# A change to a kernel

A Trainium2 kernel in raw Bass. Each change is traced through the code before it is run; then its result is given, and at the end why.

## The inputs

From the reference program:

~~~python
D_MODEL = 1024
BATCH = 1
SEQ = 256
DEPTH = 1
CHUNK = 64
Q_BLOCK = 128
N_MEM = 256
EPS = 1e-6
HG_HEADS = 4
HG_DK = 128
HG_DV = 128
HG_WIDTH = HG_HEADS * HG_DK
FOX_HEADS = 8
FOX_DH = 64
FOX_WIDTH = FOX_HEADS * FOX_DH
MEM_HEADS = 4
MEM_DH = 128
MEM_WIDTH = MEM_HEADS * MEM_DH
N_BRANCH = 3
D_FF = 2816
CONV_W = 3
IN_SPLITS = (HG_WIDTH, HG_WIDTH, HG_WIDTH, HG_WIDTH,
             FOX_WIDTH, FOX_WIDTH, FOX_WIDTH, FOX_HEADS,
             MEM_WIDTH, N_BRANCH * D_MODEL)
IN_COLS = 4 * HG_WIDTH + 3 * FOX_WIDTH + FOX_HEADS + MEM_WIDTH + N_BRANCH * D_MODEL
HEAD_DIM = 64
N_DIFF_HEADS = (D_MODEL // 2) // (2 * HEAD_DIM)
N_DIL_HEADS = (D_MODEL // 2) // HEAD_DIM
DIFF_WIDTH = N_DIFF_HEADS * 2 * HEAD_DIM
DIL_WIDTH = N_DIL_HEADS * HEAD_DIM
MIX_WIDTH = DIFF_WIDTH + DIL_WIDTH
D_FF_2 = 256 * ((8 * D_MODEL // 3 + 255) // 256)
DILATED_CONFIGS = ((128, 1), (512, 4), (2048, 16))
NUM_BUCKETS = 32
MAX_DISTANCE = 2048
_drawn_inputs = setup_inputs
def setup_inputs(seed=0):
    out = dict(first_inputs(seed))
    for name, value in second_inputs(seed + 1).items():
        if name != "x":
            out[name + "_2"] = value
    return out
def setup_inputs(seed=0):
    import zlib
    import numpy as np
    out = dict(_drawn_inputs(seed))
    spreads = {}
    factors = {'norm_mix_g': 3.459,
     'norm_mem_g': 8.0,
     'hgrn_lb_logits': 8.0,
     'hgrn_norm_g': 6.749,
     'fox_f_bias': 3.678,
     'fox_q_norm_g': 8.0,
     'fox_k_norm_g': 8.0,
     'mem_q_norm_g': 8.0,
     'mem_k_norm_g': 8.0,
     'norm_ffn_g': 11.135,
     'ffn_conv_b': 15.35,
     'ffn1_norm_2': 10.194,
     'lambda_q1_2': 200.0,
     'lambda_k2_2': 200.0,
     'ffn2_norm_2': 30.248,
     'mix_norm_2': 8.0,
     'lambda_k1_2': 64.0,
     'lambda_q2_2': 3.655,
     'subln_gain_2': 64.0,
     'rel_bias_2': 24.784}
    for name, (base, spread) in spreads.items():
        noise = np.random.default_rng([zlib.crc32(name.encode()), seed]).standard_normal(out[name].shape)
        drawn = base * np.exp(spread * noise) if base else spread * noise
        out[name] = __import__('jax').numpy.asarray(drawn.astype(out[name].dtype))
    for name, factor in factors.items():
        out[name] = (out[name] * factor).astype(out[name].dtype)
    return out
~~~

## The kernel

This version passes the check below. Parts that the changes do not touch are left out, as marked.

~~~python
import concourse.bass as bass
from concourse import mybir
from concourse.alu_op_type import AluOpType as ALU
from contextlib import ExitStack
F32 = mybir.dt.float32
F32R = mybir.dt.float32r
U8 = mybir.dt.uint8
I32 = mybir.dt.int32
ACT = mybir.ActivationFunctionType
AXX = mybir.AxisListType.X
EPS = 1e-6
ROOT = 1024 ** -0.5
# ... lines 13 to 15 left out
LEVELS = [[(b, 32, a, 32 - a) for b in range(0, 128, 32)] for a in HALVES[:5]] + [
    [(b, 32, 32, 32) for b in (0, 64)], [(0, 64, 64, 64)]]
C_ID, C_TRI, C_CM, C_FS = 0, 128, 256, 512
ROWS = {"cw": 0, "cb": 66, "lb": 88, "fq": 96, "fk": 97, "mq": 98, "mk": 99, "hg": 100, "sub": 101}
NROWS = 102
# ... lines 21 to 27 stand in the diff
MAPS2 = [("diff", h, j) for h in range(4) for j in (0, 1)] + [("dil", h) for h in range(8)]
OBANK = {("diff", 0): 6, ("diff", 1): 7, ("diff", 2): 6, ("diff", 3): 7}
class Banks:
    def __init__(self, *banks):
        self.banks, self.n = banks, 0
    def take(self):
        self.n += 1
        return self.banks[(self.n - 1) % len(self.banks)]
class Tiles:
    def __init__(self):
        self.at, self.full, self.free = {}, [0] * 8, [0] * 8
    def take(self, key, b, full=True):
        before = self.free[b]
        self.full[b] += full
        self.free[b] += 1
        self.at[key] = (b, self.full[b], self.free[b])
        return before
class Count:
    def __init__(self, sem):
        self.sem, self.n = sem, 0
    def next(self):
        self.n += 1
        return self.sem, 1
    def now(self):
        return self.sem, self.n
def ffn_plan(f, wa, a0, wv, v0, wd):
    seq = []
    for j in range(12):
        if j < 11:
            seq += [(("up", f, j, 0), cols(wa, a0 + 256 * j)), (("up", f, j, 1), cols(wv, v0 + 256 * j))]
# ... lines 58 to 60 left out
def cols(w, a, n=256):
    return w[0][:, a:a + n]
def block(w, r, nr, a, n):
    return w[0][r:r + nr, a:a + n]
def wide_units(k, w):
    return [(("wo", k, c, r), block(w, 512 * r, 512, 512 * c, 512)) for c in (1, 0) for r in (0, 1)]
def row_halves(name, w, a):
# ... lines 68 to 77 stand in the diff
    for u in range(2):
        plan += [((name, u), cols(w_in, a + 256 * u)) for name, a in (("fq", 2048), ("fk", 2560), ("fv", 3072))]
    plan += [(("mq", u), cols(w_in, 3592 + 256 * u)) for u in range(2)]
    branches = [[(("br", bi, u), block(I[name], 0, 512, 512 * u, 512)) for u in range(2)]
                for bi, name in enumerate(("w_br_hgrn", "w_br_fox", "w_br_mem"))]
    plan += branches[0][:1]
    plan += [(("mk", u), cols(I["mem_kv_w"], 256 * u)) for u in range(2)]
    plan += row_halves("mv", I["mem_kv_w"], 512)
    plan += branches[0][1:] + branches[1] + branches[2]
    plan += wide_units(1, I["w_out"])
# ... lines 88 to 95 left out
def v3(x):
    return x.rearrange("p (t n) -> p t n", t=2)
def heads(x, n):
    return x.rearrange("p (h d) -> p h d", h=n)
def build(nc, plan, I, out):
    ctx = ExitStack()
    with ctx:
        def sb(name, n, dt=F32, parts=128):
            return ctx.enter_context(nc.sbuf_tensor(name, [parts, n], dt))
        def sem(name):
# ... lines 106 to 113 stand in the diff
        X, Hn = sb("X", 2048), sb("Hn", 2048)
        XT = sb("XT", 2048)
        BIGT = sb("BIGT", 6144)
        HG = sb("HG", 5 * 1024)
        Am, Ax = sb("Am", 1024), sb("Ax", 512)
        Iv, Sg, Vt, Vm = sb("Iv", 1024), sb("Sg", 1024), sb("Vt", 1024), sb("Vm", 1024)
# ... lines 120 to 135 stand in the diff
        w1_in = [sem(f"w1_in{p}") for p in range(2)]
# ... lines 137 to 142 stand in the diff
        ps_free = [sem(f"ps_free{b}") for b in range(8)]
        w_hi, w_lo, turn_hi, down_done, half_done = (sem(n) for n in ("w_hi", "w_lo", "turn_hi", "down_done", "half_done"))
        turn_lo_half = sem("turn_lo_half")
        rstd_made, diag_made, ones_set = (sem(n) for n in ("rstd_made", "diag_made", "ones_set"))
        sq_made = sem("sq_made")
        a_seq, v_seq, p_seq = sem("a_seq"), sem("v_seq"), sem("p_seq")
        f_sig, q_sig, q_made, g_sig, g_made = (sem(n) for n in ("f_sig", "q_sig", "q_made", "g_sig", "g_made"))
        am_clear, near_placed = sem("am_clear"), sem("near_placed")
        lb_sub, lb_exp, steps_set = sem("lb_sub"), sem("lb_exp"), sem("steps_set")
        lam_mul, lam_sum, lam_exp, lam_made = (sem(n) for n in ("lam_mul", "lam_sum", "lam_exp", "lam_made"))
        f_made, k_made, f_ln = (sem(n) for n in ("f_made", "k_made", "f_ln"))
        dec_sub, dec_exp, dec_mul = (sem(n) for n in ("dec_sub", "dec_exp", "dec_mul"))
        ch_sub, ch_exp, ch_mul = (sem(n) for n in ("ch_sub", "ch_exp", "ch_mul"))
        ho_sq, ho_sum, ho_rs, ya_made = (sem(n) for n in ("ho_sq", "ho_sum", "ho_rs", "ya_made"))
        lg_neg, lg_abs, lg_exp, lg_one, lg_ln, lf_made = (
            sem(n) for n in ("lg_neg", "lg_abs", "lg_exp", "lg_one", "lg_ln", "lf_made"))
        fk_made, fq_made = (sem(n) for n in ("fk_made", "fq_made"))
        lf_clear = sem("lf_clear")
        mem_sq, mem_rs, gate_sig = (sem(n) for n in ("mem_sq", "mem_rs", "gate_sig"))
        h_sq, h_sum, h_made = (sem(n) for n in ("h_sq", "h_sum", "h_made"))
        guard, pv_done, comb_made, share_made = sem("guard"), sem("pv_done"), sem("comb_made"), sem("share_made")
        bias_neg, bias_made = sem("bias_neg"), sem("bias_made")
        oa_sq, oa_sum, oa_done, sub_made = (sem(n) for n in ("oa_sq", "oa_sum", "oa_done", "sub_made"))
        mrg_fox, mrg_all, m_hi = (sem(n) for n in ("mrg_fox", "mrg_all", "m_hi"))
        cross_made, up_made, act_made = (sem(n) for n in ("cross_made", "up_made", "act_made"))
        cv_in, cv_out, ff_act, ff_y, y_hi, y_lo = (sem(n) for n in ("cv_in", "cv_out", "ff_act", "ff_y", "y_hi", "y_lo"))
        fin_sq, fin_hn, fin_rs, fin_a, fin_v = (sem(n) for n in ("fin_sq", "fin_hn", "fin_rs", "fin_a", "fin_v"))
        fin_pre, fin_root = sem("fin_pre"), sem("fin_root")
        ident = C[:, C_ID:C_ID + 128]
        tri = C[:, C_TRI:C_TRI + 128]
        cm = C[:, C_CM:C_CM + 256]
        fsel = C[:, C_FS:C_FS + 18]
        def col(name, i=0):
            return VT[:, ROWS[name] + i:ROWS[name] + i + 1]
        Q, K, G, E0, E1 = (HG[:, 1024 * j:1024 * j + 1024] for j in range(5))
        E = (E0, E1)
        Qf, Kf = (Q, Iv[:, :]), (K, Vm[:, :])
# ... lines 180 to 186 stand in the diff
        lam4, lamp = Ax[:, 0:256], Ax[:, 256:384]
        final_gain = Q
        scratch_p, scratch_v = (small(16), small(16)), (small(16), small(16))
        stat = [(small(4), small(2)) for _ in range(5)]
# ... lines 191 to 195 left out
        ffx, ffa = small(16), small(16)
# ... lines 197 to 210 left out
        U = {key: i for i, (key, _) in enumerate(plan)}
        NU = len(plan)
        tiles = Tiles()
        at = tiles.at
        unit_end = {}
        turn_no, first_half = {}, {}
        half_count = [0]
        def full(key):
            return ps_full[at[key][0]], at[key][1]
        def free(key):
            return ps_free[at[key][0]], at[key][2]
        def emptied(key):
            return ps_free[at[key][0]], 1
        def gate_unit(u):
            return U[("gate", u // 2), u % 2]
        def raw_ready(i):
            return raw_in[i % NR], 16 * (i // NR)
        def width(i):
            return plan[i][1]
# ... lines 230 to 240 stand in the diff
            t = ps[:, 512 * at[key][0]:512 * at[key][0] + 1024].rearrange("p (m s n) -> p m s n", m=2, s=2)
            return t[:, :, 0, :], t[:, :, 1, :]
        def up_no(key):
            return 22 * key[1] + 2 * key[2] + key[3]
# ... lines 245 to 252 left out
        def turned(a, i):
            return PT[i % 2] if a == 0 else PT[i // 2 % 2] if i < 8 else PT2[i % 6]
# ... lines 255 to 262 left out
        def gain_col(g, k):
            return GT[:, 8 * g + k:8 * g + k + 1]
# ... lines 265 to 274 left out
        def pe_program(pe):
            W, T = Banks(0, 1), Banks(2, 3, 4, 5)
            WF, UP = Banks(0, 1, 6, 7), Banks(0, 6)
            def take(key, b, filled=True):
                before = tiles.take(key, b, filled)
                if before:
                    pe.wait_ge(ps_free[b], before)
                return bank[b]
            def weights(i):
                pe.wait_ge(w_lo, i + 1)
# ... lines 285 to 300 left out
            def weight_left(i, n, o):
                s = i % NS
                return (lambda k: wh[s][:, k * n + o:k * n + o + 128], lambda k: wl[s][:, k * n + o:k * n + o + 128])
# ... lines 304 to 314 left out
            def rows_out(key, banks, mid=None):
                i, b = U[key], banks.take()
                t = take(key, b)
                weights(i)
                for m in range(2):
                    ins = three(t[:, m * 256:m * 256 + 256], weight_left(i, 256, m * 128), right(hT_at),
                                EIGHT, True, True)
                    if m == 0 and mid:
                        mid()
                ins.then_inc(ps_full[b], 1)
                unit_end[i] = full(key)
# ... lines 326 to 328 left out
            def up_each(*keys):
                for key in keys:
                    b, ts = take_two(key)
# ... lines 332 to 339 left out
            def up_both(*keys):
                bs, ts = [0, 0], [None, None]
# ... lines 342 to 363 left out
            def toks_halves(name, banks, mids):
                bs = [banks.take(), banks.take()]
                for r in range(2):
                    i = U[name, r]
                    weights(i)
                    for m in range(2):
                        t = bank[bs[m]] if r else take((name, m), bs[m])
                        ins = three(t[:, :], left(hT_at, m), weight_wide(i, r), EIGHT[4 * r:4 * r + 4], r == 0, r == 1)
                        if r:
                            ins.then_inc(ps_full[bs[m]], 1)
                        elif m == 1:
                            ins.then_inc(half_done, 1)
                            half_count[0] += 1
                            unit_end[i] = (half_done, half_count[0])
                        if (r, m) in mids:
                            mids[r, m]()
                unit_end[i] = full((name, 1))
# ... lines 381 to 395 left out
            def spread(k):
                b = T.take()
                t = take(("rb", k), b)
                pe.wait_ge(diag_made, 2 * k + 2)
                if k == 0:
                    pe.wait_ge(ones_set, 1)
                for m in range(2):
                    ins = pe.matmul(t[:, m * 128:m * 128 + 128], ones[:, :], diag[:, m * 128:m * 128 + 128], start=True,
                                    stop=True)
                ins.then_inc(ps_full[b], 1)
            def norm_pair(key0, key1, k):
                keys = (key0, key1)
                bs = [[WF.take(), WF.take()] for _ in range(2)]
                ts = [None, None]
                def part(j, ks, first, last):
# ... lines 411 to 432 left out
            def up_pair(keys, k):
                bs, ts = [0, 0], [None, None]
# ... lines 435 to 443 left out
                def lows(j, ks, last):
# ... lines 445 to 447 left out
                    if last:
                        ins.then_inc(ps_full[bs[j]], 1)
                        unit_end[U[keys[j]]] = full(keys[j])
                for j in range(2):
                    bs[j], ts[j] = take_two(keys[j])
                    pe.wait_ge(w_hi, U[keys[j]] + 1)
# ... lines 454 to 457 left out
                lows(0, EIGHT[4:], False)
                lows(1, EIGHT[4:], False)
                highs(0, EIGHT[:4], False)
                lows(0, EIGHT[:4], True)
                spread(k)
                highs(1, EIGHT[:4], False)
                lows(1, EIGHT[:4], True)
# ... lines 465 to 522 stand in the diff
                pe.wait_ge(q_made, 2)
                t = take("kq", b)
                for q in range(8):
                    for x in range(0, 128, 32):
                        c = slice(q * 128 + x, q * 128 + x + 32)
                        ins = pe.matmul(t[x:x + 32, q * 32:q * 32 + 32], K[:, c], Q[:, c], start=True, stop=True)
                ins.then_inc(ps_full[b], 1)
            def level_products(n):
                pe.wait_ge(dec_mul, 2 * n + 2)
                b = T.take()
# ... lines 533 to 538 left out
                ins.then_inc(ps_full[b], 1)
            def cross_products():
# ... lines 541 to 546 left out
                ins.then_inc(ps_full[b], 1)
            def hgrn_out():
                for m in range(2):
                    t = take(("ho", m), 6 + m)
                    if m == 0:
                        pe.wait_ge(*free(("lv", 6)))
                        pe.wait_ge(near_placed, 4)
                        pe.wait_ge(*free(("hi", 1)))
# ... lines 555 to 562 left out
                    ins.then_inc(ps_full[6 + m], 1)
# ... lines 564 to 605 left out
            def pair_scores(i):
                bs = [T.take(), T.take()]
                ts = [take(("s", 1, i + j), bs[j]) for j in range(2)]
# ... lines 609 to 758 left out
            def begin_half(k, c, banks=T):
                bs = [banks.take(), banks.take()]
# ... lines 761 to 771 left out
            def second_half(k):
                ts = begin_half(k, 0)
# ... lines 774 to 781 left out
            ts = begin_half(1, 1)
# ... lines 783 to 886 left out
            ts = begin_half(4, 1, W)
# ... lines 888 to 902 left out
        def act_program(act):
            seq = Count(a_seq)
            hi_next = [0]
            def hi_to(i):
                while hi_next[0] <= min(i, NU - 1):
                    j = hi_next[0]
                    hi_next[0] += 1
                    n = width(j)
                    if j >= NS:
                        act.wait_ge(*unit_end[j - NS])
                    act.wait_ge(*raw_ready(j))
                    act.activation(wh[j % NS][:, 0:n], raw[j % NR][:, 0:n], ACT.Copy).then_inc(w_hi, 1)
            def begin(key, ahead=2):
                hi_to(U[key] + ahead)
            def turn_hi_part(key, hi, p, scale=1.0):
                act.wait_ge(*full(key))
                act.activation(hi[:, p * 512:p * 512 + 512], bank[at[key][0]][:, :], ACT.Copy,
                               scale=scale).then_inc(turn_hi, 1)
            def values_hi(key, done, hi, p):
                act.wait_ge(pv_done, done)
                act.activation(hi[:, p * 512:p * 512 + 512], bank[at[key][0]][:, :], ACT.Copy).then_inc(turn_hi, 1)
            def turn_hi_gained(key, p, g):
                act.wait_ge(*full(key))
                for j in range(2):
                    c = p * 512 + j * 256
                    act.activation(hTh[:, c:c + 256], bank[at[key][0]][:, j * 256:j * 256 + 256], ACT.Copy,
                                   scale=gain_col(g, 2 * p + j)).then_inc(*((turn_hi, 1) if j else seq.next()))
            def squares(k, half, ready=()):
                for m in range(2):
# ... lines 932 to 936 left out
                    act.activation(E0[:, m * 512:m * 512 + 512], X[:, m * 1024 + half * 512:m * 1024 + half * 512 + 512],
                                   ACT.Square, scale=ROOT, accum_out=stat[k][0][:, 2 * half + m:2 * half + m + 1]).then_inc(sq_made, 1)
            def toks_scaled(dst, key, rs, n=256):
                act.wait_ge(*full(key))
                t = bank[at[key][0]]
                act.activation(dst[:, 0, :], t[:, 0:n], ACT.Copy, scale=rs[:, 0:1]).then_inc(*seq.next())
                act.activation(dst[:, 1, :], t[:, n:2 * n], ACT.Copy, scale=rs[:, 1:2]).then_inc(*emptied(key))
            def half_scaled(dst, name, m, rs):
                act.wait_ge(*full((name, m)))
                act.activation(dst[:, m * 512:m * 512 + 512], bank[at[name, m][0]][:, :], ACT.Copy,
                               scale=rs[:, m:m + 1]).then_inc(*emptied((name, m)))
            def gained_hi(ks, g, src, made):
                for k in ks:
                    act.activation(hTh[:, k * 256:k * 256 + 256], src(k), ACT.Copy, scale=gain_col(g, k)).then_inc(made, 1)
            def norm_turns(k, hold):
# ... lines 952 to 954 left out
                act.wait_ge(*unit_end[hold])
                for p in (0, 1):
                    turn_hi_gained(("n", k, p), p, k)
            rs0, mrs = stat[0][1], mstat[1]
            act.dma_start(GT[:, :], I["gains"]).then_inc(gt_in, 16)
# ... lines 960 to 1003 stand in the diff
            act.activation(ffa, ffa, ACT.Ln).then_inc(lg_ln, 1)
            act.wait_ge(f_made, 1)
            act.activation(E1, E0, ACT.Ln).then_inc(f_ln, 1)
            begin(("hi", 1))
            for m in range(2):
                half_scaled(Iv, "hi", m, rs0)
            hi_to(gate_unit(0) + 2)
# ... lines 1011 to 1013 left out
            def gate_sigmoid(j):
# ... lines 1015 to 1017 left out
                act.activation(g, g, ACT.Sigmoid).then_inc(gate_sig, 1)
# ... lines 1019 to 1029 left out
            for u in range(12):
# ... lines 1031 to 1037 left out
                elif u == 7:
# ... lines 1039 to 1041 left out
                    for x in range(0, 128, 32):
                        act.activation(heads(Am[x:x + 32, :], 8)[:, :, x:x + 32], heads(Near[x:x + 32, :], 8),
                                       ACT.Copy).then_inc(near_placed, 1)
# ... lines 1045 to 1185 left out
            def ffn(f, k, yT_free, k_next):
                for j in range(11):
# ... lines 1188 to 1205 left out
                    if f == 0:
                        for m in range(2):
                            act.activation(c[:, m * 256:m * 256 + 256], g[:, m * 256:m * 256 + 256], ACT.Identity,
                                           scale=col("cw", 44 + 2 * j + m), bias=col("cb", 2 * j + m)).then_inc(cv_in, 1)
# ... lines 1210 to 1320 left out
        def dve_program(dve):
            seq = Count(v_seq)
            lo_next = [0]
            def lo_to(i):
                while lo_next[0] <= min(i, NU - 1):
                    j = lo_next[0]
                    lo_next[0] += 1
                    n = width(j)
                    dve.wait_ge(w_hi, j + 1)
                    dve.tensor_tensor(wl[j % NS][:, 0:n], raw[j % NR][:, 0:n], wh[j % NS][:, 0:n].bitcast(F32),
                                      ALU.subtract).then_inc(w_lo, 1)
# ... lines 1332 to 1339 left out
            def begin(key, ahead=2):
                lo_to(U[key] + ahead)
# ... lines 1342 to 1357 left out
            def rstd_pair(s0, s1, y):
# ... lines 1359 to 1362 left out
                for r in range(3):
# ... lines 1364 to 1369 left out
                    dve.scalar_tensor_tensor(out=y, in0=t, scalar=1.5, in1=y, op0=ALU.add,
                                             op1=ALU.mult).then_inc(*(seq.next() if r < 2 else (rstd_made, 1)))
            def norm_end(k):
# ... lines 1373 to 1375 left out
                dve.wait_ge(rstd_made, k + 1)
# ... lines 1377 to 1379 left out
            def spread_out(k):
                dve.wait_ge(*full(("rb", k)))
                dve.tensor_copy(RB[:, :], bank[at["rb", k][0]][:, 0:256]).then_inc(*emptied(("rb", k)))
# ... lines 1383 to 1390 left out
            def pair_scaled(dst, key, scale=None):
                dve.wait_ge(*full(key + (1,)))
                for m in range(2):
                    o, i = dst[:, m * 256:m * 256 + 256], bank[at[key + (m,)][0]][:, 0:256]
                    if scale is None:
                        ins = dve.tensor_tensor(o, i, RB[:, :], ALU.mult)
                    else:
                        ins = dve.scalar_tensor_tensor(out=o, in0=i, scalar=scale, in1=RB[:, :], op0=ALU.mult, op1=ALU.mult)
                    ins.then_inc(*emptied(key + (m,)))
            def up_sums(dst, key):
                n, d, (t, _) = up_no(key), v3(dst), sums(key)
                dve.wait_ge(cross_made, n + 1)
                for m in range(2):
                    dve.tensor_tensor(d[:, m, :], t[:, m, :], v3(crossed_out(n))[:, m, :],
                                      ALU.add).then_inc(*emptied((key, key + ("x",))[m]))
            def rows_scaled(dst, key, scale=None):
                o, i = v3(dst), v3(bank[at[key][0]][:, :])
                dve.wait_ge(*full(key))
                if scale is None:
                    ins = dve.tensor_tensor(o, i, by_token(2), ALU.mult)
                else:
                    ins = dve.scalar_tensor_tensor(out=o, in0=i, scalar=scale, in1=by_token(2), op0=ALU.mult, op1=ALU.mult)
                ins.then_inc(*emptied(key))
            def gained_lo(ks, g, src, hi_made, made):
                for k in ks:
                    c = slice(k * 256, k * 256 + 256)
# ... lines 1417 to 1457 stand in the diff
            dve.wait_ge(*seq.now())
            dve.tensor_tensor(lbe[:, 0:4], L0, lbm, ALU.subtract).then_inc(lb_sub, 1)
            dve.tensor_tensor(lbe[:, 4:8], L1, lbm, ALU.subtract).then_inc(lb_sub, 1)
            dve.wait_ge(lb_exp, 1)
# ... lines 1462 to 1478 left out
            dve.tensor_tensor(ffa, ffa, ffx, ALU.max).then_inc(lg_abs, 1)
            dve.wait_ge(*seq.now())
            dve.tensor_scalar(E0, E0, 2.0 ** -63, None, ALU.max).then_inc(f_made, 1)
            dve.wait_ge(f_made, 1)
            dve.tensor_scalar(K, E0, -1.0, 1.0, ALU.mult, ALU.add).then_inc(k_made, 1)
            def level_sub(n):
                half = HALVES[n]
                v, g = (x.rearrange("p (a c b) -> p a c b", c=2, b=half) for x in (E[n % 2], G))
                end = g[:, :, 0, half - 1:half].to_broadcast([128, 512 // half, half])
                if n >= 2:
                    dve.wait_ge(*full(("lv", n - 2)))
                dve.tensor_tensor(v[:, :, 0, :], end, g[:, :, 0, :], ALU.subtract).then_inc(dec_sub, 1)
                if half < 64:
                    dve.tensor_tensor(v[:, :, 1, :], g[:, :, 1, :], end, ALU.subtract).then_inc(dec_sub, 1)
# ... lines 1493 to 1499 left out
            def near_out(key, n, a):
                mk = masks[:, n * 32 + a:n * 32 + 32].unsqueeze(1).to_broadcast([128, 8, 32 - a])
                dve.wait_ge(*full(key))
                dve.copy_predicated(heads(Near, 8)[:, :, a:32], mk,
                                    heads(bank[at[key][0]][:, 0:256], 8)[:, :, a:32]).then_inc(*emptied(key))
# ... lines 1505 to 1629 left out
            def guards(a, i):
                mn, _, _ = attended(a)
# ... lines 1632 to 1977 left out
            for h in range(2):
                x, key = xs[:, 256 * h:256 * h + 256], ("last", h)
                dve.wait_ge(*full(key))
                dve.scalar_tensor_tensor(out=x, in0=bank[at[key][0]][:, 0:256], scalar=0.5, in1=x, op0=ALU.mult,
                                         op1=ALU.add).then_inc(*emptied(key))
# ... lines 1983 to 1989 left out
        def pool_program(pool):
# ... lines 1991 to 2006 left out
            pool.memset(ones[:, :], 1.0).then_inc(ones_set, 1)
# ... lines 2008 to 2017 left out
            pool.tensor_tensor(lam, lams[:, 0:1], lams[:, 1:2], ALU.subtract).then_inc(*seq.next())
            pool.wait_ge(*seq.now())
            pool.tensor_scalar(lam, lam, 0.8 - 0.6, None, ALU.add).then_inc(lam_made, 1)
            pool.wait_ge(*full(("rb", 0)))
# ... lines 2022 to 2028 stand in the diff
            pool.wait_ge(lg_exp, 1)
            pool.tensor_scalar(ffa, ffa, 1.0, None, ALU.add).then_inc(lg_one, 1)
            pool.tensor_scalar(ffx, ffx, 0.0, None, ALU.min).then_inc(*seq.next())
            pool.wait_ge(lg_ln, 1)
            pool.wait_ge(*seq.now())
            for a in (0, 8, 64, 72):
                pool.tensor_tensor(v3(diag[:, :])[:, :, a:a + 8], v3(ffx), v3(ffa), ALU.subtract).then_inc(lf_made, 1)
# ... lines 2036 to 2061 left out
            for p in range(4):
                d = merged[:, p * 512:p * 512 + 512]
                pool.wait_ge(*free(("br", 1, p // 2, p % 2)))
                pool.tensor_tensor(d, d, BIGT[:, 2048 + p * 512:2048 + p * 512 + 512], ALU.add).then_inc(mrg_fox, 1)
# ... lines 2066 to 2068 left out
            va = OA[:, :].rearrange("p (a d) -> p a d", d=128)
            pool.tensor_tensor(va, va, oay.unsqueeze(2).to_broadcast([128, 8, 128]), ALU.mult).then_inc(oa_done, 1)
        def sp_program(sp):
            def load(i):
                if i >= NR + 2:
# ... lines 2074 to 2080 stand in the diff
                sp.dma_start(raw[2][:, c], I["units"][2, :, c]).then_inc(w1_in[p], 16)
            load(3)
            load(4)
            sp.dma_start(v3(X[:, :]), I["x"][0].rearrange("(t p) n -> p t n", p=128)).then_inc(x_in, 16)
            sp.dma_start(C[:, :], I["const"]).then_inc(c_in, 16)
            sp.dma_start(VT[:, :], I["columns"]).then_inc(vt_in, 16)
            sp.dma_start(lam4, I["lambdas"]).then_inc(lam_in, 16)
            sp.dma_start(fb, I["forget_bias"]).then_inc(fb_in, 16)
            sp.dma_start(masks[:, :], I["masks"]).then_inc(masks_in, 16)
            for i in range(5, NU):
                if i == U["hi", 0]:
                    sp.dma_start(v3(Hn[:, :]), I["mem"][0].rearrange("(t p) n -> p t n", p=128)).then_inc(mem_in, 16)
                    sp.dma_start(XT[:, :], I["mem_turned"]).then_inc(mt_in, 16)
# ... lines 2094 to 2131 left out
def laid_out(inputs):
    import numpy as np
    I = {name: np.asarray(a) for name, a in inputs.items()}
    c, masks, row, times, log_times = constants()
    weights = weight_plan(I)
    plan = [(key, w.shape[0] // 128 * w.shape[1]) for key, w in weights]
    units = np.zeros((len(plan), 128, 2048), np.float32)
    for i, (_, w) in enumerate(weights):
        units[i, :, 0:plan[i][1]] = w.reshape(-1, 128, w.shape[1]).transpose(1, 0, 2).reshape(128, -1)
    def turned(x):
        return x.T.reshape(-1, 128, x.shape[0]).transpose(1, 0, 2).reshape(128, -1)
    def as_columns(v):
        return np.reshape(v, (-1, 128)).T
    columns = np.zeros((128, NROWS), np.float32)
    columns[:, 0:66] = as_columns(I["ffn_conv_w"][0])
    columns[:, 66:88] = as_columns(I["ffn_conv_b"][0])
    columns[:, 88:96] = as_columns(I["hgrn_lb_logits"])
    for name, g in (("fq", "fox_q_norm_g"), ("fk", "fox_k_norm_g"), ("mq", "mem_q_norm_g"), ("mk", "mem_k_norm_g"),
                    ("hg", "hgrn_norm_g"), ("sub", "subln_gain_2")):
        columns[:, ROWS[name]] = np.resize(I[g][0], 128)
    bias = np.zeros((128, 16, 256), np.float32)
    for n in range(16):
# ... lines 2154 to 2162 stand in the diff
    return plan, {name: np.ascontiguousarray(a) for name, a in arrays.items()}
def kernel(**inputs):
    import concourse.bacc as _bacc
    from concourse import mybir as _mybir
    from concourse.bass_utils import run_bass_kernel_spmd as _run
    nc = _bacc.Bacc("TRN2", target_bir_lowering=False, num_devices=1)
    plan, laid = laid_out(inputs)
    arrays, aps = {}, {}
    for name, a in laid.items():
        arrays[f"in_{name}"] = a
        aps[name] = nc.dram_tensor(f"in_{name}", a.shape, _mybir.dt.from_np(a.dtype), kind="ExternalInput").ap()
# ... lines 2174 to 2177 left out
~~~

## The check

Each version is built for the chip and then run in the instruction-level simulator with its race detector on. The run must end, and the outputs must be finite and agree with the reference within bounds. A version can fail by a data race, a semaphore race, a deadlock, NaN or inf, wrong values, a read of memory that it has not written, or a refusal by the build. The simulator fills memory that was never written with NaN and refuses most reads of bytes that still belong to an earlier tile. The race detector takes semaphore waits and drains, with what follows from them, as order. Queue order serves between TensorE's matmuls and transposes, except in the row-tile case below; on another engine it does not order a compute instruction's write after an earlier compute instruction's read, whatever the distance. It also counts as data races, when nothing orders them, two engines on one PSUM bank and 32-partition quadrant, reads included; two matmuls from different row tiles of one tiling mode into one bank and quadrant; and two Pool instructions in which different Q7 cores both read or both write the same 16 partitions, the cores being counted from each operand's start partition. A wait on an engine's compute instruction covers its earlier compute instructions. Most reads of SBUF or PSUM bytes last written under another tensor's name are refused, padding included.

## Change 1, to the kernel above

~~~diff
--- before.py
+++ after.py
@@ -21,7 +21,7 @@
 GAINS = ("norm_mix_g", "norm_ffn_g", "ffn1_norm_2", "mix_norm_2", "ffn2_norm_2", "norm_mem_g")
 EIGHT = tuple(range(8))
 PIECES = ((0,), (1,), (2,), (3,), (4, 5), (6, 7))
-LAST = len(PIECES) - 1
+STEP = 520
 MAGIC = float(0x5F3759DF)
 HEADS = [("fq", 0), ("fk", 0), ("fq", 1), ("fk", 1), ("mq", 0), ("mq", 1), ("mk", 0), ("mk", 1)]
 MAPS1 = [("fox", h) for h in range(8)] + [("mem", h) for h in range(4)]
@@ -68,10 +68,9 @@
     return [((name, r), block(w, 512 * r, 512, a, 512)) for r in range(2)]
 def weight_plan(I):
     w_in, w_in2 = I["w_in"], I["w_in_2"]
-    plan = [("ff", cols(w_in, 3584, 8))]
+    plan = row_halves("hg", w_in, 1536)
     plan += [(("hf", u), cols(w_in, 512 + 256 * u)) for u in range(2)]
     plan += [(("hq", u), cols(w_in, 256 * u)) for u in range(2)]
-    plan += row_halves("hg", w_in, 1536)
     plan += row_halves("hi", w_in, 1024)
     for c in range(6):
         plan += row_halves(("gate", c), w_in, 4104 + 512 * c)
@@ -106,8 +105,11 @@
             return ctx.enter_context(nc.semaphore(name))
         NR, NS = 3, 3
         raw = [sb(f"raw{i}", 2048) for i in range(NR)]
-        wh = [sb(f"wh{i}", 2048, F32R) for i in range(NS)]
-        wl = [sb(f"wl{i}", 2048, F32R) for i in range(NS)]
+        C, GT, masks, F2 = sb("C", 544), sb("GT", 112), sb("masks", 6 * 32, U8), sb("F2", 256)
+        Wh = sb("Wh", 64 + 2048 * NS, F32R)
+        sm, RB = sb("sm", 704), sb("RB", 256)
+        Wl = sb("Wl", 64 + 2048 * NS, F32R)
+        wh, wl = ([w[:, 64 + 2048 * i:2112 + 2048 * i] for i in range(NS)] for w in (Wh, Wl))
         hT = sb("hT", 4096, F32R)
         hTh, hTl = hT[:, 0:2048], hT[:, 2048:4096]
         yTh, yTl = sb("yTh", 1024, F32R), sb("yTl", 1024, F32R)
@@ -120,16 +122,13 @@
         P = [sb(f"P{i}", 512) for i in range(2)]
         PT = [sb(f"PT{i}", 512) for i in range(2)]
         Near = PT[0][:, 0:256]
-        C, sm = sb("C", 544), sb("sm", 640)
-        RB, diag, ones = sb("RB", 256), sb("diag", 256), sb("ones", 128)
-        F2 = sb("F2", 256)
-        GT, masks, VT = sb("GT", 112), sb("masks", 6 * 32, U8), sb("VT", NROWS)
+        diag, ones, VT = sb("diag", 256), sb("ones", 128), sb("VT", NROWS)
         ps = ctx.enter_context(nc.psum_tensor("ps", [128, 4096], F32))
         bank = [ps[:, 512 * i:512 * i + 512] for i in range(8)]
         used = [0]
         def small(n):
             used[0] += n
-            assert used[0] <= 640
+            assert used[0] <= 704
             return sm[:, used[0] - n:used[0]]
         raw_in = [sem(f"raw_in{i}") for i in range(NR)]
         first_in = [sem(f"first_in{p}") for p in range(len(PIECES))]
@@ -137,6 +136,7 @@
         x_in, c_in, gt_in, vt_in, fb_in, lam_in, masks_in, mem_in, mt_in, gain_in, bias_in, out_st = (
             sem(n) for n in ("x_in", "c_in", "gt_in", "vt_in", "fb_in", "lam_in", "masks_in", "mem_in", "mt_in", "gain_in",
                              "bias_in", "out_st"))
+        ff_hi, ff_lo, x0_hi = sem("ff_hi"), sem("ff_lo"), sem("x0_hi")
         xt_hi, xt_lo, mt_hi, mt_lo = (sem(n) for n in ("xt_hi", "xt_lo", "mt_hi", "mt_lo"))
         w0_hi, w0_lo, w1_hi, w1_lo = (sem(n) for n in ("w0_hi", "w0_lo", "w1_hi", "w1_lo"))
         ps_full = [sem(f"ps_full{b}") for b in range(8)]
@@ -180,7 +180,9 @@
         QA, KA = BIGT[:, 4096:5120], BIGT[:, 5120:6144]
         QB, KB = Q, K
         ROW = (slice(0, 64), slice(64, 128))
-        first = BIGT[:, 0:4096].rearrange("p (k s n) -> p k s n", s=2, n=256)
+        first = BIGT[:, :].rearrange("p (k n) -> p k n", n=768)
+        first_h, first_l = (w[:, 0:8 * STEP].rearrange("p (k n) -> p k n", n=STEP) for w in (Wh, Wl))
+        gate_columns = GT[:, 48:112].rearrange("p (k n) -> p k n", n=8)
         merged, times = BIGT[:, 0:2048], K[:, 0:256]
         OA = Sg
         PT2 = PT + [Hn[:, 512 * j:512 * j + 512] for j in range(4)]
@@ -230,11 +232,17 @@
         def hT_at(k):
             return hTh[:, k * 256:k * 256 + 256], hTl[:, k * 256:k * 256 + 256]
         def x_first(k):
-            return first[:, k, 0, :]
+            return first[:, k, 0:256]
         def mem_turned(k):
             return XT[:, k * 256:k * 256 + 256]
-        def first_wide(w, ks):
-            return w[:, ks[0] * 256:ks[-1] * 256 + 256].rearrange("p (k n) -> p k n", n=256)
+        def w_first(k):
+            return first[:, k, 256:768]
+        def x_split(k):
+            return (xt_hi, k) if k else (x0_hi, 1)
+        def first_split(k, part, unit):
+            return (unit, k // 4 + 1) if k % 4 == 3 else (part, k + 1 - k // 4)
+        def first_done(k, part, unit):
+            return (unit if k % 4 == 3 else part), 1
         def hT_both(k):
             return hT[:, :].rearrange("p (s n) -> p s n", s=2)[:, :, k * 256:k * 256 + 256]
         def sums(key):
@@ -465,58 +473,43 @@
             pe.wait_ge(ones_set, 1)
             for n in range(9):
                 pe.matmul(bank[5][:, 0:128], ones[:, :], ones[:, :], start=True, stop=True)
-            i_ff, b_ff = U["ff"], T.take()
-            t_ff = take("ff", b_ff)
-            i, bs = U["hf", 0], [WF.take(), WF.take()]
-            ts = [take(("hf", 0, m), bs[m]) for m in range(2)]
-            for n, ks in enumerate(PIECES):
-                for k in ks:
-                    w = slice(k * 8, k * 8 + 8)
-                    (xh, xl), o = hT_at(k), t_ff[0:8, 0:256]
-                    pe.wait_ge(xt_hi, k + 1)
-                    if k == 0:
-                        pe.wait_ge(w_hi, i_ff + 1)
-                    pe.matmul(o, wh[i_ff][:, w], xh, start=k == 0, stop=False)
-                    pe.wait_ge(xt_lo, k + 1)
-                    pe.matmul(o, wh[i_ff][:, w], xl, start=False, stop=False)
-                    if k == 0:
-                        weights(i_ff)
-                    ins = pe.matmul(o, wl[i_ff][:, w], xh, start=False, stop=k == 7)
-                if n == LAST:
-                    ins.then_inc(ps_full[b_ff], 1)
-                pe.wait_ge(*((w0_hi, n + 1) if n < LAST else (w_hi, i + 1)))
-                for m in range(2):
-                    for k in ks:
-                        for part, x in enumerate(hT_at(k)):
-                            pe.matmul(ts[m][:, 0:256], weight_left(i, 256, m * 128)[0](k), x, start=k == 0 and part == 0,
-                                      stop=False)
-                pe.wait_ge(*((w0_lo, n + 1) if n < LAST else (w_lo, i + 1)))
-                for m in range(2):
-                    for k in ks:
-                        ins = pe.matmul(ts[m][:, 0:256], weight_left(i, 256, m * 128)[1](k), hT_at(k)[0], start=False, stop=k == 7)
-                    if n == LAST:
-                        ins.then_inc(ps_full[bs[m]], 1)
-            unit_end[i_ff], unit_end[i] = full("ff"), full(("hf", 0, 1))
-            i, b = U["hf", 1], WF.take()
-            t = take(("hf", 1), b)
+            bs = [[WF.take(), WF.take()] for _ in range(2)]
+            ts = [[take(("hg", m, c), bs[c][m]) for c in range(2)] for m in range(2)]
+            edge = ((0, 256), (256, STEP))
+            def first_products(k, x, w, begin, end):
+                for m in range(2):
+                    for c, (a, z) in enumerate(edge):
+                        ins = pe.matmul(ts[m][c][:, 0:z - a], x[:, m * 128:m * 128 + 128], w[:, k, a:z], start=begin, stop=end)
+                        if end:
+                            ins.then_inc(ps_full[bs[c][m]], 1)
+            for k in EIGHT:
+                xh, xl = hT_at(k)
+                pe.wait_ge(*x_split(k))
+                pe.wait_ge(*first_split(k, w0_hi, w_hi))
+                if k == 0:
+                    pe.wait_ge(ff_hi, 1)
+                first_products(k, xh, first_h, k == 0, False)
+                pe.wait_ge(xt_lo, k + 1)
+                first_products(k, xl, first_h, False, False)
+                pe.wait_ge(*first_split(k, w0_lo, w_lo))
+                if k == 0:
+                    pe.wait_ge(ff_lo, 1)
+                first_products(k, xh, first_l, False, k == 7)
+            unit_end[U["hg", 0]] = unit_end[U["hg", 1]] = full(("hg", 1, 1))
+            i, b = U["hf", 0], T.take()
+            t = take(("hf", 0), b)
             for m in range(2):
                 for n, ks in enumerate((EIGHT[0:4], EIGHT[4:8])):
                     if m == 0:
                         pe.wait_ge(*((w_lo, i + 1) if n else (w1_lo, 1)))
                     ins = three(t[:, m * 256:m * 256 + 256], weight_left(i, 256, m * 128), right(hT_at), ks, n == 0, n == 1)
             ins.then_inc(ps_full[b], 1)
-            unit_end[i] = full(("hf", 1))
-            rows_out(("hq", 0), WF)
-            rows_out(("hq", 1), T, mid=lambda: spread(0))
-            toks_halves("hg", WF, {})
-            def forget_turn():
-                b = T.take()
-                t = take("fft", b)
-                pe.wait_ge(*free("ff"))
-                for m in range(2):
-                    ins = pe.transpose(t[:, m * 8:m * 8 + 8], F2[0:8, m * 128:m * 128 + 128], ident[0:8, 0:8])
-                ins.then_inc(ps_full[b], 1)
-            toks_halves("hi", WF, {(0, 0): forget_turn})
+            unit_end[i] = full(("hf", 0))
+            rows_out(("hf", 1), T)
+            rows_out(("hq", 0), T, mid=lambda: spread(0))
+            rows_out(("hq", 1), WF)
+            WF.n = 6
+            toks_halves("hi", WF, {})
             def own_products():
                 b = T.take()
                 pe.wait_ge(k_made, 1)
@@ -960,44 +953,49 @@
             act.wait_ge(ones_set, 1)
             act.activation(lams, ones[:, 0:2], ACT.Copy).then_inc(*seq.next())
             act.wait_ge(gt_in, 16)
+            act.activation(first_h[:, :, 512:STEP], gate_columns, ACT.Copy).then_inc(ff_hi, 1)
             for n, ks in enumerate(PIECES):
                 act.wait_ge(first_in[n], 16)
-                gained_hi(ks, 0, x_first, xt_hi)
-                if n == 0:
-                    act.activation(wh[0][:, 0:64], GT[:, 48:112], ACT.Copy).then_inc(w_hi, 1)
-                act.activation(first_wide(wh[1], ks), first[:, ks[0]:ks[-1] + 1, 1, :],
-                               ACT.Copy).then_inc(*((w0_hi, 1) if n < LAST else (w_hi, 1)))
+                for k in ks:
+                    if k:
+                        gained_hi((k,), 0, x_first, xt_hi)
+                    act.activation(first_h[:, k, 0:512], w_first(k), ACT.Copy).then_inc(*first_done(k, w0_hi, w_hi))
             for p in range(2):
                 c = slice(p * 1024, p * 1024 + 1024)
                 act.wait_ge(w1_in[p], 16)
                 act.activation(wh[2][:, c], raw[2][:, c], ACT.Copy).then_inc(*((w_hi, 1) if p else (w1_hi, 1)))
             hi_next[0] = 3
-            hi_to(U["hq", 1])
+            hi_to(U["hq", 0])
             act.wait_ge(x_in, 16)
             squares(0, 1)
             squares(0, 0)
-            hi_to(U["hg", 0])
+            hi_to(U["hq", 1])
+            act.wait_ge(rstd_made, 1)
+            for m in range(2):
+                for c in (1, 0):
+                    t, x = bank[at["hg", m, c][0]], m * 512 + c * 256
+                    act.wait_ge(*full(("hg", m, c)))
+                    if c:
+                        act.activation(ffx[:, 8 * m:8 * m + 8], t[:, 256:264], ACT.Copy,
+                                       scale=rs0[:, m:m + 1]).then_inc(*seq.next())
+                    act.activation(Sg[:, x:x + 256], t[:, 0:256], ACT.Copy, scale=rs0[:, m:m + 1]).then_inc(*emptied(("hg", m, c)))
+            for m in range(2):
+                for c in range(2):
+                    act.wait_ge(*free(("hg", m, c)))
+                act.activation(P[m][:, :], Sg[:, m * 512:m * 512 + 512], ACT.Sigmoid).then_inc(g_sig, 1)
             for u in range(2):
                 s = E0[:, u * 512:u * 512 + 512]
-                act.wait_ge(*free(("hf", 0, 1) if u == 0 else ("hf", 1)))
+                act.wait_ge(*free(("hf", u)))
                 act.activation(s, s, ACT.Sigmoid).then_inc(f_sig, 1)
             for u in range(2):
                 begin(("hq", u))
                 act.wait_ge(*free(("hq", u)))
                 act.activation(E1[:, u * 512:u * 512 + 512], Q[:, u * 512:u * 512 + 512], ACT.Sigmoid).then_inc(q_sig, 1)
-            for r in range(2):
-                begin(("hg", r))
-            act.wait_ge(rstd_made, 1)
-            for m in range(2):
-                half_scaled(Sg, "hg", m, rs0)
-                act.wait_ge(*free(("hg", m)))
-                act.activation(P[m][:, :], Sg[:, m * 512:m * 512 + 512], ACT.Sigmoid).then_inc(g_sig, 1)
             act.wait_ge(lb_sub, 2)
             act.activation(lbe, lbe, ACT.Exp).then_inc(lb_exp, 1)
             act.wait_ge(lam_sum, 1)
             act.activation(lams, lams, ACT.Exp).then_inc(lam_exp, 1)
             begin(("hi", 0))
-            toks_scaled(v3(ffx), "fft", rs0, 8)
             act.wait_ge(lg_abs, 1)
             act.activation(ffa, ffa, ACT.Exp, scale=-1.0).then_inc(lg_exp, 1)
             act.wait_ge(lg_one, 1)
@@ -1417,41 +1415,44 @@
                     dve.wait_ge(hi_made, k + 1)
                     dve.scalar_tensor_tensor(out=hTl[:, c], in0=src(k), scalar=gain_col(g, k), in1=hTh[:, c].bitcast(F32),
                                              op0=ALU.mult, op1=ALU.subtract).then_inc(made, 1)
-            for n, ks in enumerate(PIECES):
-                gained_lo(ks, 0, x_first, xt_hi, xt_lo)
-                if n == 0:
-                    dve.wait_ge(w_hi, 1)
-                    dve.tensor_tensor(wl[0][:, 0:64], GT[:, 48:112], wh[0][:, 0:64].bitcast(F32), ALU.subtract).then_inc(w_lo, 1)
-                dve.wait_ge(*((w0_hi, n + 1) if n < LAST else (w_hi, 2)))
-                dve.tensor_tensor(first_wide(wl[1], ks), first[:, ks[0]:ks[-1] + 1, 1, :], first_wide(wh[1], ks).bitcast(F32),
-                                  ALU.subtract).then_inc(*((w0_lo, 1) if n < LAST else (w_lo, 1)))
+            dve.wait_ge(gt_in, 16)
+            dve.wait_ge(first_in[0], 16)
+            dve.tensor_scalar(hTh[:, 0:256], x_first(0), gain_col(0, 0), None, ALU.mult).then_inc(x0_hi, 1)
+            for k in EIGHT:
+                c = slice(k * 256, k * 256 + 256)
+                dve.wait_ge(*x_split(k))
+                dve.scalar_tensor_tensor(out=hTl[:, c], in0=x_first(k), scalar=gain_col(0, k), in1=hTh[:, c].bitcast(F32),
+                                         op0=ALU.mult, op1=ALU.subtract).then_inc(xt_lo, 1)
+                if k == 0:
+                    dve.wait_ge(ff_hi, 1)
+                    dve.tensor_tensor(first_l[:, :, 512:STEP], gate_columns, first_h[:, :, 512:STEP].bitcast(F32),
+                                      ALU.subtract).then_inc(ff_lo, 1)
+                dve.wait_ge(*first_split(k, w0_hi, w_hi))
+                dve.tensor_tensor(first_l[:, k, 0:512], w_first(k), first_h[:, k, 0:512].bitcast(F32),
+                                  ALU.subtract).then_inc(*first_done(k, w0_lo, w_lo))
             for p in range(2):
                 c = slice(p * 1024, p * 1024 + 1024)
                 dve.wait_ge(*((w_hi, 3) if p else (w1_hi, 1)))
                 dve.tensor_tensor(wl[2][:, c], raw[2][:, c], wh[2][:, c].bitcast(F32),
                                   ALU.subtract).then_inc(*((w_lo, 1) if p else (w1_lo, 1)))
             lo_next[0] = 3
-            dve.wait_ge(*full("ff"))
-            dve.tensor_copy(F2[0:8, 0:256], bank[at["ff"][0]][0:8, 0:256]).then_inc(*emptied("ff"))
-            lo_to(U["hq", 1])
+            lo_to(U["hq", 0])
             dve.wait_ge(c_in, 16)
             norm_end(0)
-            lo_to(U["hg", 0])
+            lo_to(U["hq", 1])
             spread_out(0)
-            pair_scaled(E0[:, 0:512], ("hf", 0))
-            rows_scaled(E0[:, 512:1024], ("hf", 1))
+            for u in range(2):
+                rows_scaled(E0[:, u * 512:u * 512 + 512], ("hf", u))
+            for m in range(2):
+                s = Sg[:, m * 512:m * 512 + 512]
+                dve.wait_ge(g_sig, m + 1)
+                dve.tensor_tensor(s, s, P[m][:, :], ALU.mult).then_inc(g_made, 1)
             for u in range(2):
                 begin(("hq", u))
                 s = Q[:, u * 512:u * 512 + 512]
                 rows_scaled(s, ("hq", u))
                 dve.wait_ge(q_sig, u + 1)
                 dve.tensor_tensor(s, s, E1[:, u * 512:u * 512 + 512], ALU.mult).then_inc(q_made, 1)
-            for r in range(2):
-                begin(("hg", r))
-            for m in range(2):
-                s = Sg[:, m * 512:m * 512 + 512]
-                dve.wait_ge(g_sig, m + 1)
-                dve.tensor_tensor(s, s, P[m][:, :], ALU.mult).then_inc(g_made, 1)
             L0, L1 = VT[:, ROWS["lb"]:ROWS["lb"] + 4], VT[:, ROWS["lb"] + 4:ROWS["lb"] + 8]
             dve.wait_ge(vt_in, 16)
             dve.tensor_tensor(lbm, L0, L1, ALU.max).then_inc(*seq.next())
@@ -2022,7 +2023,8 @@
             pool.memset(diag[:, :], 0.0).then_inc(lf_clear, 1)
             pool.wait_ge(lf_clear, 1)
             pool.wait_ge(fb_in, 16)
-            pool.wait_ge(*free("fft"))
+            for m in range(2):
+                pool.wait_ge(*free(("hg", m, 1)))
             pool.tensor_tensor(v3(ffx), v3(ffx), fb.unsqueeze(1).to_broadcast([128, 2, 8]), ALU.add).then_inc(*seq.next())
             pool.wait_ge(*seq.now())
             pool.tensor_scalar(ffa, ffx, -1.0, None, ALU.mult).then_inc(lg_neg, 1)
@@ -2074,7 +2076,7 @@
                     sp.wait_ge(w_lo, i - NR + 1)
                 sp.dma_start(raw[i % NR][:, 0:width(i)], I["units"][i, :, 0:width(i)]).then_inc(raw_in[i % NR], 16)
             for n, ks in enumerate(PIECES):
-                c = slice(ks[0] * 512, ks[-1] * 512 + 512)
+                c = slice(ks[0] * 768, ks[-1] * 768 + 768)
                 sp.dma_start(BIGT[:, c], I["first"][:, c]).then_inc(first_in[n], 16)
             for p in range(2):
                 c = slice(p * 1024, p * 1024 + 1024)
@@ -2154,9 +2156,10 @@
         seen = row >= 0 if n < 8 else (row >= 0) & (times > 0)
         bias[:, n, :] = np.where(seen, I["rel_bias_2"][np.maximum(row, 0), n], np.float32(-BIG))
     lambdas = np.concatenate([I[g][0] for g in ("lambda_q1_2", "lambda_k1_2", "lambda_q2_2", "lambda_k2_2")])
-    first = np.stack([turned(I["x"][0]).reshape(128, 8, 256), units[1].reshape(128, 8, 256)], 2)
-    arrays = {"x": I["x"], "mem": I["mem"], "final": I["final_norm_2"], "units": units, "first": first.reshape(128, 4096),
-              "mem_turned": turned(I["mem"][0]), "gains": np.concatenate([as_columns(I[g][0]) for g in GAINS] + [units[0, :, 0:64]], 1),
+    first = np.concatenate([turned(I["x"][0]).reshape(128, 8, 256), units[0:2].reshape(2, 128, 4, 512).transpose(1, 0, 2, 3).reshape(128, 8, 512)], 2)
+    forget = I["w_in"][0][:, 3584:3592].reshape(8, 128, 8).transpose(1, 0, 2).reshape(128, 64)
+    arrays = {"x": I["x"], "mem": I["mem"], "final": I["final_norm_2"], "units": units, "first": first.reshape(128, 6144),
+              "mem_turned": turned(I["mem"][0]), "gains": np.concatenate([as_columns(I[g][0]) for g in GAINS] + [forget], 1),
               "columns": columns, "bias": bias.reshape(128, 4096), "times": log_times,
               "lambdas": np.tile(lambdas, (128, 1)), "forget_bias": np.tile(I["fox_f_bias"][0], (128, 1)),
               "const": c, "masks": masks}
~~~

### Trace

1. The hunks in order.
 - Constants: LAST goes, STEP = 520.
 - Plan: `ff` leaves, `hg` moves to the front. Units are now hg 0,1; hf 2,3; hq 4,5; hi 6,7; gates from 8.
 - SBUF: wh/wl become views of Wh/Wl (64 + 6144 columns); C, GT, masks, F2, sm, RB are reordered; sm is 704.
 - Semaphores ff_hi, ff_lo, x0_hi are new.
 - `first` takes all of BIGT, 768 per k; first_h/first_l are 8 x 520 views; helpers are added.
 - PE: hg with the forget columns runs first in banks 0, 1, 6, 7; hf, hq follow; fft goes.
 - ACT: conversion, hg evacuation, and order change.
 - DVE: x0, splits, and order change.
 - Pool: waits on hg. SP: 768 steps. Host: layouts.

2. Space. The old printed tiles come to 52006 words: 18432 raw/wh/wl, 6144 hT and yT, 6144 X/Hn/XT, 6144 BIGT, 5120 HG, 1536 Am/Ax, 4096 Iv..Vm, 2048 P/PT, and 2342 small ones (masks 192 bytes = 48 words). That is 208024 bytes. Growth is 64 + 64 + 64 words = 768 bytes, giving 208792. The Trainium skill gives about 208 KiB usable, 212992 bytes, so about 4200 remain. The semaphore list adds up to about 134, below the 256 on the core, of which some are reserved.

3. Views. `w[:, 64 + 2048 * i:2112 + 2048 * i]` gives slot 0 = 64..2112, slot 1 = 2112..4160, slot 2 = 4160..6208. first_h is 0..4160. Does it overlap unit 2 in slot 2? No: 8 * 520 = 4160 ends exactly there. Slots 0 and 1 are units 0 and 1, the hg units that first_h stands for.

4. Host layout. units[0:2] each hold 4 chunks of 512, so (2,128,4,512) transposed to (128,2,4,512) gives chunk k = 4r + kk, 512 wide. Beside 256 columns of x that is 768, and 8 * 768 = 6144 = BIGT's width. `forget` lands at k*8 + head, which `gate_columns` reads as (k, 8). SP's pieces 768*ks[0]..768*ks[-1]+768 match; piece 4 carries k = 4, 5.

5. Split counts. `first_done` increments w0_hi at k = 0, 1, 2, 4, 5, 6 and w_hi at 3 and 7. `first_split`: k=0 gives (w0_hi,1); k=2 gives 3; k=3 gives (w_hi,1); k=4 gives 5-1 = 4; k=6 gives 7-1 = 6; k=7 gives (w_hi,2). Unit 2 makes w_hi 3, which DVE's `(w_hi, 3)` expects. The lo side is alike, so SP's load(5), waiting for w_lo 3, still covers raw[2].

6. xt_hi now has only 7 increments. `x_split(k)` asks (xt_hi, k) for k >= 1, and ACT skips k = 0 through `if k:`, so k=1 gives 1 and k=7 gives 7. k=0 uses x0_hi, which DVE increments. DVE reads GT and BIGT there itself: `dve.wait_ge(gt_in, 16)` and `dve.wait_ge(first_in[0], 16)` order both DMAs. It then rereads hTh on its own engine, after waiting x0_hi 1, as the skill's VectorE page demands for a same-engine read-after-write. A mult of an SBUF tensor by a [P,1] SBUF scalar is legal.

7. PE's first products. ts[m][c]: hg(0,0) bank 0, hg(0,1) bank 6, hg(1,0) bank 1, hg(1,1) bank 7. Widths are 256 and 264, within one bank. Would one start erase another sum? Each group has its own bank; begin is true only in the k=0 xh pass. At k=7 the lo pass stops and increments each bank once; (1,1) is last, so `full(("hg", 1, 1))` marks all reads done. Forget columns: PE waits ff_hi before k=0's hi product and ff_lo before its lo product; each writer fills all eight k at once.

8. Slot reuse. ACT's `hi_to(U["hq", 0])` writes units 3 and 4 after `unit_end[0]`, `unit_end[1]`, both the last hg product. PE had waited for w_lo 2, so DVE's reads of first_h are over too. DVE writes wl[0] after w_hi 4, which follows the same wait. Raw slots 0 and 1 had no earlier data, as the first units come through BIGT.

9. Banks afterwards. T: hf0 2, hf1 3, hq0 4, rb 5, then "kq" 2 again, as before with ff, hq1, rb, fft. WF: four takes, hq1 bank 0, then `WF.n = 6` makes hi take 6 and 7 and end at 8, the old count. hq1 waits ps_free[0] 1, hi waits ps_free[6] and [7] 1, each given by one `emptied`. The warm-up matmuls in bank 5 precede rb on the same engine.

10. ACT evacuation. For m=0, c=1: ffx[0:8] from t[:,256:264], then Sg[256:512], incrementing ps_free[6]; c=0 then fills Sg[0:256]. Does Pool see ffx? It waits free hg(m,1), an ACT increment after the ffx write, and that covers ACT's earlier instruction. The scale rs0 is guarded by rstd_made. The sigmoid waits both frees before reading Sg. DVE multiplies Sg by P only after g_sig.

11. Could the reorder deadlock? ACT: units 3, 4 (need hg done), squares, unit 5 (needs full hf0), rstd_made. DVE: lo 3, 4, norm_end (needs squares), lo 5, spread_out. PE: hf0, hf1 (w_lo 4), hq0 (w_lo 5), with spread in the middle waiting for diag_made from DVE. No cycle. Next, DVE scales hf0 and hf1 without ACT, then waits g_sig, which ACT gives after rstd_made. ACT waits hf frees, already given. At hq0 ACT does hi_to(6) (needs full hf1) and DVE lo_to(6) waits w_hi 7. At hq1 both reach unit 7 = hi1, needing full hq0. So PE's hi finds w_lo 7 and 8.

12. Removed begins and waits. Old `begin(("hg", 1))` reached hi1; `begin(("hq", 1))` reaches it now. `rows_scaled(("hf", 0))` uses by_token(2), whose definition is left out; it already served hf1, and spread_out precedes it. E0 was written by squares, which norm_end awaits before RB can exist. The removed transpose took its wait on ff with it, and nothing printed needs that. SP's Hn and XT loads move one load earlier; no printed earlier user of either exists. Later users of F2 and BIGT's upper part are left out.

13. Weighing. No fault was met. The riskiest new access is the overlaid first_h being overwritten by unit 3, closed by `unit_end[U["hg", 0]] = unit_end[U["hg", 1]] = full(("hg", 1, 1))`. The remaining doubt lies in unprinted lines that may name the removed keys or F2. The forecast is a pass.

Verdict before the run: it passes the check (chance of passing: 86 in 100).

### Result

The version passed the check.

## Why change 1 passed

A near version failed with a semaphore race:

~~~text
SemaphoreRace: Activation (I-6399) increments semaphore 125:xt_hi from 1 to 2 and is not ordered after DVE (I-7787)'s wait for it >= 1, which can be met by DVE (I-7785) (incremented it to 1) and also by this update: on hardware the wait may pass after either.
~~~

From that version to this one:

~~~diff
--- before.py
+++ after.py
@@ -137,5 +137,5 @@
             sem(n) for n in ("x_in", "c_in", "gt_in", "vt_in", "fb_in", "lam_in", "masks_in", "mem_in", "mt_in", "gain_in",
                              "bias_in", "out_st"))
-        ff_hi, ff_lo = sem("ff_hi"), sem("ff_lo")
+        ff_hi, ff_lo, x0_hi = sem("ff_hi"), sem("ff_lo"), sem("x0_hi")
         xt_hi, xt_lo, mt_hi, mt_lo = (sem(n) for n in ("xt_hi", "xt_lo", "mt_hi", "mt_lo"))
         w0_hi, w0_lo, w1_hi, w1_lo = (sem(n) for n in ("w0_hi", "w0_lo", "w1_hi", "w1_lo"))
@@ -238,4 +238,6 @@
         def w_first(k):
             return first[:, k, 256:768]
+        def x_split(k):
+            return (xt_hi, k) if k else (x0_hi, 1)
         def first_split(k, part, unit):
             return (unit, k // 4 + 1) if k % 4 == 3 else (part, k + 1 - k // 4)
@@ -483,5 +485,5 @@
             for k in EIGHT:
                 xh, xl = hT_at(k)
-                pe.wait_ge(xt_hi, k + 1)
+                pe.wait_ge(*x_split(k))
                 pe.wait_ge(*first_split(k, w0_hi, w_hi))
                 if k == 0:
@@ -1416,7 +1418,10 @@
             dve.wait_ge(gt_in, 16)
             dve.wait_ge(first_in[0], 16)
-            dve.tensor_scalar(hTh[:, 0:256], x_first(0), gain_col(0, 0), None, ALU.mult).then_inc(xt_hi, 1)
+            dve.tensor_scalar(hTh[:, 0:256], x_first(0), gain_col(0, 0), None, ALU.mult).then_inc(x0_hi, 1)
             for k in EIGHT:
-                gained_lo((k,), 0, x_first, xt_hi, xt_lo)
+                c = slice(k * 256, k * 256 + 256)
+                dve.wait_ge(*x_split(k))
+                dve.scalar_tensor_tensor(out=hTl[:, c], in0=x_first(k), scalar=gain_col(0, k), in1=hTh[:, c].bitcast(F32),
+                                         op0=ALU.mult, op1=ALU.subtract).then_inc(xt_lo, 1)
                 if k == 0:
                     dve.wait_ge(ff_hi, 1)
~~~

The easiest place to break is the first x chunk. DVE writes `hTh[:, 0:256]` itself, while ACT, skipping k = 0 through `if k:`, writes chunks 1 to 7. Both engines start after `first_in` pieces, and nothing makes ACT's chunk 1 follow DVE's chunk 0.

The near version counted both on `xt_hi`: DVE's `tensor_scalar` ended in `.then_inc(xt_hi, 1)` and the readers waited for k + 1. The message names DVE's own wait for >= 1, met by DVE (I-7785) or by Activation (I-6399). The Activation instruction is likely the `gained_hi((k,), 0, x_first, xt_hi)` for k = 1. If it came first, a chunk-0 wait would pass with chunk 0 unfinished. PE's old `pe.wait_ge(xt_hi, k + 1)` was open in the same way, though the message does not name it.

This version gives DVE its own `x0_hi`, and `return (xt_hi, k) if k else (x0_hi, 1)` routes PE and DVE alike. Then `xt_hi` counts ACT's chunks 1 to 7 in order, and each value has one meaning. The deciding rule comes from the message: no unordered second increment may be able to meet a wait in place of the one it counts. The skill's VectorE page says why DVE must wait on its own write at all. In the old kernel ACT alone made all eight increments through `gained_hi(ks, 0, x_first, xt_hi)`.

On a chip. No chip run of this version is shown, and a pass in the simulator leaves that open.

The trace in hindsight. The forecast was right. Step 6 decided it: `xt_hi` has seven increments from ACT, k = 0 has `x0_hi` from DVE, and k = 7 waits for 7. It checked these counts but did not say that a shared semaphore would race, and the last step named the overlay of slot 0 as the riskiest access instead.

Recounts agree: 52006 words, 208792 bytes after growth, 134 semaphores, `hi` in banks 6 and 7. The pass settles for the simulator the doubt over left-out users of `F2` and of BIGT's upper part, and the space total. Step 12 rested partly on the unprinted `by_token`.

To carry over. When one chunk of a sequence moves to another engine, check whether both engines now increment the semaphore that counts the chunks; unless their increments are ordered, a wait for chunk k can be met by the other engine's chunk.
